# A change to a kernel

A Trainium2 kernel in raw Bass. Each change is traced through the code before it is run; then its result is given, and at the end why.

## The inputs

From the reference program:

~~~python
D_MODEL = 1024
BATCH = 1
SEQ = 1024
DEPTH = 2
DEC_BATCH = 8
DEC_SEQ = 1
PAST_LEN = 4096
PAGE_SIZE = 128
HEAD_DIM = 64
N_Q_HEADS = 8
N_KV_HEADS = 2
Q_PER_KV = N_Q_HEADS // N_KV_HEADS
ATTN_DIM = N_Q_HEADS * HEAD_DIM
KV_DIM = N_KV_HEADS * HEAD_DIM
CONV_GROUPS = 8
CONV_DIM = CONV_GROUPS * HEAD_DIM
MIX_DIM = ATTN_DIM + CONV_DIM
IN_DIM = ATTN_DIM + 2 * KV_DIM + 3 * CONV_DIM
WINDOW = 128
ATTN_BLOCK = 128
CONV_K = 3
ROPE_THETA = 10000.0
N_GROUPS = 4
EXPERTS_PER_GROUP = 8
N_EXPERTS = N_GROUPS * EXPERTS_PER_GROUP
TOP_K = 2
D_EXPERT = 512
MOE_BLOCK = 256
LN_EPS = 1e-5
DEEPNORM_ALPHA = (2 * DEPTH) ** 0.25
DEEPNORM_BETA = (8 * DEPTH) ** -0.25
kernel_name = 'hymba_swa_sinkconv_hmoe_step'
_drawn_inputs = setup_inputs
def setup_inputs(seed: int = 0) -> dict:
    key = jax.random.key(seed)
    ks = jax.random.split(key, 20)
    def nrm(k, shape, scale):
        return jax.random.normal(k, shape, jnp.float32) * scale
    buf = min(WINDOW, PAST_LEN)
    return {
        'x_prompt': nrm(ks[0], (BATCH, SEQ, D_MODEL), 1.0),
        'x_sample': nrm(ks[1], (DEC_BATCH, DEC_SEQ, D_MODEL), 1.0),
        'cache_k_win': nrm(ks[2], (DEPTH, DEC_BATCH, buf, N_KV_HEADS, HEAD_DIM), 1.0),
        'cache_v_win': nrm(ks[3], (DEPTH, DEC_BATCH, buf, N_KV_HEADS, HEAD_DIM), 1.0),
        'state_conv': nrm(ks[4], (DEPTH, DEC_BATCH, CONV_K - 1, CONV_DIM), 1.0),
        'w_in': nrm(ks[5], (DEPTH, D_MODEL, IN_DIM), D_MODEL ** -0.5),
        'w_o': nrm(ks[6], (DEPTH, MIX_DIM, D_MODEL), MIX_DIM ** -0.5 * DEEPNORM_BETA),
        'attn_sinks': nrm(ks[7], (DEPTH, N_Q_HEADS), 0.5),
        'conv_w': nrm(ks[8], (DEPTH, CONV_K, CONV_DIM), CONV_K ** -0.5),
        'ln1_g': 1.0 + nrm(ks[9], (DEPTH, D_MODEL), 0.02),
        'ln1_b': nrm(ks[10], (DEPTH, D_MODEL), 0.02),
        'w_router_group': nrm(ks[11], (DEPTH, D_MODEL, N_GROUPS), D_MODEL ** -0.5),
        'b_router_group': nrm(ks[12], (DEPTH, N_GROUPS), 0.01),
        'w_router_expert': nrm(ks[13], (DEPTH, D_MODEL, N_EXPERTS), D_MODEL ** -0.5),
        'b_router_expert': nrm(ks[14], (DEPTH, N_EXPERTS), 0.01),
        'w_gate': nrm(ks[15], (DEPTH, N_EXPERTS, D_MODEL, D_EXPERT), D_MODEL ** -0.5),
        'w_up': nrm(ks[16], (DEPTH, N_EXPERTS, D_MODEL, D_EXPERT), D_MODEL ** -0.5),
        'w_down': nrm(ks[17], (DEPTH, N_EXPERTS, D_EXPERT, D_MODEL), D_EXPERT ** -0.5 * DEEPNORM_BETA),
        'ln2_g': 1.0 + nrm(ks[18], (DEPTH, D_MODEL), 0.02),
        'ln2_b': nrm(ks[19], (DEPTH, D_MODEL), 0.02),
    }
def setup_inputs(seed=0):
    import zlib
    import numpy as np
    out = dict(_drawn_inputs(seed))
    spreads = {}
    factors = {'attn_sinks': 42.527, 'b_router_expert': 16.948, 'b_router_group': 8.0}
    for name, (base, spread) in spreads.items():
        noise = np.random.default_rng([zlib.crc32(name.encode()), seed]).standard_normal(out[name].shape)
        drawn = base * np.exp(spread * noise) if base else spread * noise
        out[name] = __import__('jax').numpy.asarray(drawn.astype(out[name].dtype))
    for name, factor in factors.items():
        out[name] = (out[name] * factor).astype(out[name].dtype)
    return out
~~~

## The kernel

This version passes the check below. Parts that the changes do not touch are left out, as marked.

~~~python
from contextlib import ExitStack, contextmanager
import numpy as np
import concourse.bass as bass
from concourse import mybir
F32 = mybir.dt.float32
I32 = mybir.dt.int32
ALU = mybir.AluOpType
ACT = mybir.ActivationFunctionType
AX = mybir.AxisListType
P = 128
DM = 1024
KD = DM // P
DEPTH = 2
SEQ = 1024
NS = 8
T = SEQ + NS
NB = SEQ // P
NT = NB + 1
HD, NH, NKV = 64, 8, 2
QPK = NH // NKV
NG, NE_G = 4, 8
# ... lines 22 to 24 left out
NR = NG + NE
CG = 4
NTILE = 6 + 3 * CG
CH = T // 3
NCH = 3
OVER = (2 * T) // P
FIRST = 2
WIDE = 18
NPAIR = NE - WIDE
HALF = P // 2
NBLK = NE + OVER
# ... lines 36 to 42 stand in the diff
BASE = 2
BY_POOL = ("xg_in0", "xg_in1", "sc_out0", "sc_out1", "ov_x", "ov_sc")
NONE = 4096
EARLY = NT - 2
PAST = 4096
def settle(eng, passed):
    eng.sem_inc(passed, 1)
class Steps:
# ... lines 51 to 59 left out
    def link(self, ins):
        self.mark(ins)
        self.wait()
    @contextmanager
    def loop(self, count, per):
        base, n = self.base, self.n
        if self.passed is not None:
            settle(self.eng, self.passed)
        with self.eng.Fori(0, count) as i:
            self.base, self.n = base + n + i * per, 0
            yield i
            assert self.n == per, self.n
        self.base, self.n = base, n + count * per
def build(nc, a):
    ctx = ExitStack()
    with ctx:
        def sb(name, shape, dt=F32):
            return ctx.enter_context(nc.sbuf_tensor(name, shape, dt))
        def sem(name):
            return ctx.enter_context(nc.semaphore(name))
        def ds(i, n):
            return bass.ds(i, n)
        ident = sb("ident", [P, P])
# ... lines 83 to 96 left out
        convw = sb("convw", [P, DEPTH, CG, 3])
        wr = sb("wr", [P, DEPTH, KD, NR])
        br = sb("br", [P, DEPTH, NR])
        lnp = sb("lnp", [P, 4, DM])
        mhalf = sb("mhalf", [P, 1])
# ... lines 102 to 108 stand in the diff
        gate = sb("gate", [P, 2, NT])
        token = sb("token", [P, 2, NT])
        bias_row = sb("bias_row", [P, NE])
        cols64 = sb("cols64", [64, 4])
        sample_ws = sb("sample_ws", [P, 1760])
        mixS = sb("mixS", [P, KD, NS])
# ... lines 115 to 124 left out
        sm = sb("sm", [P, 2, 5, QPK])
        rl = sb("rl", [P, NH])
        smp = sb("smp", [64, 8])
# ... lines 128 to 134 stand in the diff
            if len(shape) == 2:
                return v.rearrange("p (a b) -> p a b", a=shape[0])
            if len(shape) == 4:
                return v.rearrange("p (a b c d) -> p a b c d", a=shape[0], b=shape[1], c=shape[2])
            if len(shape) == 3:
                return v.rearrange("p (a b c) -> p a b c", a=shape[0], b=shape[1])
            return v
# ... lines 142 to 149 left out
        acc = at(28528, SEQ)
        sS = at(0, 2, QPK, 2 * P)
        pT = at(2048, 2, QPK, 2, P)
# ... lines 153 to 161 stand in the diff
            n = int(np.prod(shape))
            w = sample_ws[0:parts, off:off + n]
            return w.rearrange("p (a b) -> p a b", a=shape[0]) if len(shape) == 2 else w
        qz = ws(0, NS * 72)
        ptz = ws(576, NS * 72)
        ss = ws(1152, P + 1, parts=64)
# ... lines 168 to 172 left out
        wo = at(29552, KD, DM)
# ... lines 174 to 183 left out
        before = ws(288, NT, NE)
        total = ws(576, 2, NE)
        versus = ws(640, NE, parts=64)
        perm = ws(672, 64, parts=64)
        dplace = ws(736, NE, parts=NE)
        kcol = ws(768, 8, parts=64)
# ... lines 190 to 195 stand in the diff
        over_prod = at(2880, 2, NT, NE)
        ork = at(3456, 8, 2 * NT)
        oki = at(3600, 2 * NT).bitcast(I32)
        wg = (at(8256, KD, DE), at(0, KD, DE))
        wu = (at(12352, KD, DE), at(4096, KD, DE))
# ... lines 201 to 208 left out
        x1r = [at(32336 + 1024 * t, DM) for t in range(NB)] + [at(27496, DM, parts=NS)]
        y0 = [at(8256 + 1024 * t, DM) for t in range(NT)]
        x2 = at(16448, 2, DM)
        LN2_ORDER = [NB] + list(range(NB))
        ps = ctx.enter_context(nc.psum_tensor("ps", [P, 8, 512], F32))
        s = {n: sem(n) for n in (
# ... lines 215 to 221 stand in the diff
            "small_out", "rk_m", "rk_c", "rk_r", "rk_inv", "idx_ready", "rk_total", "rk_count", "rk_perm", "rk_order",
            "rk_found", "rk_turned", "rk_foundT", "rk_ranked", "order_ready", "ranked_ready", "rk_done",
            "ov_m", "ov_inv", "ov_idx",
            "wg_in0", "wg_in1", "wu_in0", "wu_in1", "wd_in0", "wd_in1", "xg_in0", "xg_in1", "xg_mm",
            "xg_a", "xg_d", "gu_mm", "silu", "h_ready", "dn_mm", "y_a", "y_d", "sc_out0", "sc_out1", "ht_mm", "ht_a", "ht_d",
            "dve_step", "pool_step",
            "pe_passed", "dve_passed", "pool_passed", "sp_passed", "rk_exp", "rk_soft",
            "ys_free", "ov_xin", "ov_out", "ov_w", "ov_x", "ov_col", "ov_xt", "ov_xa", "ov_gu", "ov_silu", "ov_h", "ov_dn", "ov_y", "ov_sc")}
        N_CONST = 18
        block = ctx.enter_context(nc.Block())
        SIGNALS = {
            "sync": (
                "const_in", "copied", "ident_in", *(f"l2_in{t}" for t in range(NT)), "lnp_in", "ov_w", "small_out", "smp_in", "state_in", "w_in0",
# ... lines 235 to 241 stand in the diff
                "act_ev", "ht_a", "ot_ev", "ov_silu", "ov_xa", "p_ready", "pt_ev", "rk_exp", "silu",
# ... lines 243 to 249 stand in the diff
            "gpsimd": (
                "cos_done", "gate_staged", "l2_rstd", "ln_rstd", "ov_col", "ov_out", "ov_xin", "smp_q",
                "stage_done", "state_set", "ys_free"),
# ... lines 253 to 257 left out
        def _(sp):
# ... lines 259 to 270 left out
            def x_tile(t, slot, rows):
                sp.dma_start(x2[0:rows, slot], a["x_all"][ds(t * P, rows), :]).then_inc(s[f"xin{slot}"], 16)
            sp.dma_start(ident[:], a["c_ident"]).then_inc(s["ident_in"], 16)
# ... lines 274 to 282 left out
            def w_tile(c, slot):
                sp.wait_ge(s["proj_mm"], BASE + c * NCH)
# ... lines 285 to 291 left out
            with sp.Fori(0, DEPTH) as l:
# ... lines 293 to 295 left out
                sp.dma_start(st[:], a["state"][l]).then_inc(s["state_in"], 16)
                sp.dma_start(lnp[:].rearrange("p a d -> p (a d)"), a["ln"][l].partition_broadcast(P)
# ... lines 298 to 304 stand in the diff
                        w_tile(NTILE * l + 3 * i + slot + 3, slot)
                def res_in(b, slot, rows, pos):
                    sp.wait_ge(s["ln_add"], BASE + NT * l + max(pos - 1, 0))
                    settle(sp, s["sp_passed"])
                    sp.dma_start(xres[0:rows, slot], a["y_all"][l, ds(b * P, rows), :]
                                 ).then_inc(s[f"xr_in{slot}"], 16)
                def x1_out(b, slot, rows, pos):
                    sp.wait_ge(s["x1_ready"], BASE + NT * l + pos + 1)
                    settle(sp, s["sp_passed"])
                    for dst in (a["xs1"], a["ytok"][0]):
                        sp.dma_start(dst[ds(b * P, rows), :], x1[0:rows, slot]).then_inc(s[f"x1_out{slot}"], 16)
                sp.wait_ge(s["copied"], BASE + 16)
                sp.wait_ge(s["conv_done"], BASE + (l + 1) * CG)
                sp.wait_ge(s["stage_done"], BASE + NB * l + 1)
# ... lines 319 to 337 left out
                def gate_up_in(n, slot, e):
                    sp.wait_ge(s["gu_mm"], BASE + 2 * (NE * l + n) + 2)
# ... lines 340 to 344 left out
                def down_in(n, slot, e):
                    sp.wait_ge(s["dn_mm"], BASE + NE * l + n + 1)
# ... lines 347 to 351 left out
                sp.wait_ge(s["stage_done"], BASE + NB * (l + 1))
# ... lines 353 to 382 left out
                with sp.If(sp.value_load(over[0:1, OVER:OVER + 1], min_val=0, max_val=OVER) > 0):
                    sp.wait_ge(s["dn_mm"], BASE + NE * (l + 1) + 2)
                    settle(sp, s["sp_passed"])
                    with sp.Fori(0, OVER) as o:
                        sp.wait_ge(s["ov_dn"], BASE + OVER * l + o)
# ... lines 388 to 417 left out
        def _(pe):
            raise_to_base(pe, "tensor")
            mm = nc.tensor.matmul
            tr = nc.tensor.transpose
            pe.sem_inc(s["xt_mm"], 2)
            pe.sem_inc(s["proj_mm"], 6)
            pe.sem_inc(s["wo_mm"], 2)
            pe.sem_inc(s["gu_mm"], 4)
            pe.sem_inc(s["dn_mm"], 2)
# ... lines 427 to 448 left out
            with pe.Fori(0, DEPTH) as l:
                pe.wait_ge(s["xt_a"], BASE + NT * (l + 1) + 2)
                def project(c, slot, half, turn):
                    pe.wait_ge(s[f"w_in{slot}"], BASE + 16 * (6 * l + turn + 1))
                    for ch in range(NCH):
                        pe.wait_ge(s["act_ev"], BASE + (l * NTILE + c) * NCH + ch + 1)
# ... lines 455 to 457 left out
                        last.then_inc(s["proj_mm"], 1)
                def rotate(r):
                    for ch in range(NCH):
                        i = NCH * r + ch
                        pe.wait_ge(s["act_ev"], BASE + (l * NTILE + r) * NCH + ch + 1 + 6)
# ... lines 463 to 479 left out
                def sample_probs():
# ... lines 481 to 484 left out
                    tr(ps[0:NS, 7, 128:256], zT[:, 5, SEQ:T], ident[:]).then_inc(s["smp_t"], 1)
                def sample_values():
# ... lines 487 to 489 left out
                    mm(ps[0:64, 7, 256:384], pnew, vnew, start=False, stop=True).then_inc(s["smp_o"], 1)
                def sample_turned():
                    pe.wait_ge(s["smp_sel"], BASE + l + 1)
                    settle(pe, s["pe_passed"])
                    tr(ps[0:64, 7, 384:448], osel, ident[0:64, 0:64]).then_inc(s["smp_ot"], 1)
                sample_after = {7: sample_scores, 8: sample_probs, 9: sample_values, 10: sample_turned}
                for c in range(6, NTILE):
# ... lines 497 to 540 stand in the diff
                    if rows == P:
                        pe.wait_ge(s["ot_ev"], BASE + NB * l + pos)
                    else:
# ... lines 544 to 562 left out
                def x1_transposed(pos, slot, rows):
                    m = NT * l + pos
                    pe.wait_ge(s["x1_ready"], BASE + m + 1)
                    if rows < P:
                        settle(pe, s["pe_passed"])
                    for k in range(KD):
# ... lines 569 to 609 stand in the diff
                    n = (tiles.stop - tiles.start) * NE
                    mm(ps[:, bank, 0:n], upper[:], M[:, tiles].rearrange("p t e -> p (t e)"), start=True, stop=False)
                    mm(ps[:, bank, 0:n], ones[:], before[:, tiles].rearrange("p t e -> p (t e)"), start=False, stop=True
                       ).then_inc(s["rk_c"], 1)
                def placed(part, tiles):
                    pe.wait_ge(s["rk_r"], BASE + 2 * l + part + 1)
                    for k in range(2):
                        for t in range(tiles.start, tiles.stop):
                            last = mm(ps[:, 1, 0:2 * NE], slot_of[:, k, t], block_of[:, k, t].rearrange("p q e -> p (q e)"),
                                      start=(part == 0 and k == 0 and t == 0), stop=(part == 1 and k == 1 and t == NT - 1))
# ... lines 620 to 629 stand in the diff
                mm(ps[0:64, 3, NE:NE + 1], total.rearrange("p a e -> p (a e)"), ones[:, 0:1], start=True, stop=True
                   ).then_inc(s["rk_count"], 1)
                placed(1, late)
                pe.wait_ge(s["rk_perm"], BASE + l + 1)
                settle(pe, s["pe_passed"])
                mm(ps[0:1, 3, 64:64 + NE], cols64[0:NE, 2:3], perm[0:NE, 0:NE], start=True, stop=True)
                mm(ps[:, 3, 96:96 + NE], ones[0:NE], dplace, start=True, stop=True).then_inc(s["rk_order"], 1)
                pe.wait_ge(s["rk_found"], BASE + l + 1)
                settle(pe, s["pe_passed"])
                tr(ps[0:64, 2, 128:256], found, ident[:]).then_inc(s["rk_turned"], 1)
                pe.wait_ge(s["rk_foundT"], BASE + l + 1)
                settle(pe, s["pe_passed"])
                mm(ps[:, 2, 256:320], foundT, perm, start=True, stop=True).then_inc(s["rk_ranked"], 1)
# ... lines 643 to 654 left out
                def gate_up(e, slot, turn, rows):
# ... lines 656 to 661 left out
                    for q in range(2):
# ... lines 663 to 674 left out
                        last.then_inc(s["gu_mm"], 1)
                def hidden_turned(e, rows):
# ... lines 677 to 679 left out
                    for q in range(2):
# ... lines 681 to 686 left out
                        last.then_inc(s["ht_mm"], 1)
                def down(e, slot, turn, rows):
# ... lines 689 to 705 left out
                    last.then_inc(s["dn_mm"], 1)
# ... lines 707 to 723 left out
                with pe.If(pe.value_load(over[0:1, OVER:OVER + 1], min_val=0, max_val=OVER) > 0):
# ... lines 725 to 729 left out
                    last.then_inc(s["ov_inv"], 1)
# ... lines 731 to 735 left out
                    with pe.Fori(0, OVER) as o:
# ... lines 737 to 740 left out
                        last.then_inc(s["ov_xt"], 1)
# ... lines 742 to 748 left out
                        last.then_inc(s["ov_gu"], 1)
                        pe.wait_ge(s["ov_h"], BASE + n + 1)
# ... lines 751 to 754 left out
                        last.then_inc(s["ov_dn"], 1)
                with pe.Else():
                    pe.sem_inc(s["ov_inv"], 1)
                    pe.sem_inc(s["ov_xt"], OVER)
                    pe.sem_inc(s["ov_gu"], OVER)
                    pe.sem_inc(s["ov_dn"], OVER)
# ... lines 761 to 766 left out
        def _(act):
            raise_to_base(act, "scalar")
            act.sem_inc(s["xt_a"], 2)
            act.sem_inc(s["act_ev"], 6)
# ... lines 771 to 781 left out
            with act.Fori(0, DEPTH) as l:
                def evict(c, half, dst):
                    for ch in range(NCH):
                        n = (l * NTILE + c) * NCH + ch
                        act.wait_ge(s["proj_mm"], BASE + n + 1 + 6)
                        nc.scalar.copy(dst[:, ch * CH:(ch + 1) * CH], ps[:, 3 * half + ch, 0:CH]
                                       ).then_inc(s["act_ev"], 1)
                for c in range(5):
                    act.wait_ge(s["rot_mm"], BASE + 15 * l + max(c - 1, 0) * NCH)
                    act.wait_ge(s["cos_done"], BASE + 15 * l + max(c - 1, 0) * NCH)
                    evict(c, c % 2, ztmp[:, c % 2])
                evict(5, 1, zT[:, 5])
                for c in range(6, NTILE):
                    if c % 3 == 0:
                        act.wait_ge(s["conv_done"], BASE + CG * l + c // 3 - 2)
# ... lines 797 to 801 left out
                def softmax(b):
                    n = NB * l + b
                    for h in range(NKV):
                        act.wait_ge(s["sm_ready"], BASE + 2 * n + h + 1)
# ... lines 806 to 808 left out
                        nc.scalar.activation(sm[:, h, 4], sm[:, h, 2], ACT.Exp).then_inc(s["p_ready"], 1)
                def pt_evict(b):
                    n = NB * l + b
                    act.wait_ge(s["pv_mm"], BASE + n)
                    for h in range(NKV):
                        act.wait_ge(s["pt_mm"], BASE + 2 * n + h + 1)
                        nc.scalar.copy(pT[:, h].rearrange("p j w k -> p (j w k)"),
                                       ps[:, 2 * h:2 * h + 2, :].rearrange("p a b -> p (a b)")
                                       ).then_inc(s["pt_ev"], 1)
                def x1t_evict(pos, rows):
                    m = NT * l + pos
                    act.wait_ge(s["x1t_mm"], BASE + m + 1)
                    act.wait_ge(s["rt_mm"], BASE + m)
                    nc.scalar.copy(x1T[:, 0:4, 0:rows],
# ... lines 823 to 829 stand in the diff
                def weights_exp(part, tiles):
                    act.wait_ge(s["rk_soft"], BASE + 2 * l + part + 1)
# ... lines 832 to 850 left out
                def xg_evict(e, slot, rows):
                    n = NE * l + e
                    act.wait_ge(s["xg_mm"], BASE + n + 3)
                    act.wait_ge(s["gu_mm"], BASE + 2 * n + 2)
                    nc.scalar.copy(xgT[:, slot, 0:4, 0:rows], ps[:, 0, :].rearrange("p (k t) -> p k t", k=4)[:, :, 0:rows]
                                   ).then_inc(s["xg_a"], 1)
                def silu(e, rows):
                    n = NE * l + e
                    for q in range(2):
                        act.wait_ge(s["gu_mm"], BASE + 2 * n + q + 1 + 4)
# ... lines 861 to 863 left out
                def ht_evict(e, rows):
                    n = NE * l + e
                    act.wait_ge(s["ht_mm"], BASE + 2 * n + 1)
                    nc.scalar.copy(hT[:, 0:2, 0:rows], ps[:, 4, 0:256].rearrange("p (f t) -> p f t", f=2)[:, :, 0:rows]
                                   ).then_inc(s["ht_a"], 1)
                def y_evict(e, slot, rows):
                    n = NE * l + e
                    act.wait_ge(s["dn_mm"], BASE + n + 3)
# ... lines 872 to 888 left out
                with act.If(act.value_load(over[0:1, OVER:OVER + 1], min_val=0, max_val=OVER) > 0):
                    with act.Fori(0, OVER) as o:
                        n = OVER * l + o
                        act.wait_ge(s["ov_xt"], BASE + n + 1)
                        nc.scalar.copy(xgT[:, 0].rearrange("p k t -> p (k t)"),
                                       ps[:, 0:2, :].rearrange("p a b -> p (a b)")).then_inc(s["ov_xa"], 1)
                        act.wait_ge(s["ov_gu"], BASE + n + 1)
# ... lines 896 to 907 left out
        def _(dve):
# ... lines 909 to 914 left out
            v.memset(kwin[:], 0.0).then_inc(s["init"], 1)
            v.memset(vnat[:], 0.0).then_inc(s["init"], 1)
            v.memset(logits[:], 0.0).then_inc(s["init"], 1)
# ... lines 918 to 954 left out
            with step.loop(DEPTH, STEPS_LAYER) as l:
                for r in range(5):
                    for ch in range(NCH):
# ... lines 958 to 964 left out
                        v.tensor_tensor(zT[:, r, cols], zT[:, r, cols], rot[:, i % 2], ALU.add
                                        ).then_inc(s["rope_done"], 1)
# ... lines 967 to 977 left out
                def sample_weights():
# ... lines 979 to 982 left out
                    v.tensor_scalar(diag, ident[0:64, 0:64], ssn[:, P:P + 1], None, ALU.mult).then_inc(s["smp_p"], 1)
# ... lines 984 to 988 left out
                def sample_mixed():
                    dve.wait_ge(s["smp_o"], BASE + l + 1)
                    step.link(v.tensor_scalar(osel, ps[0:64, 7, 256:256 + HD], half_mask[:, 0:1], None, ALU.mult))
# ... lines 992 to 998 stand in the diff
                    dve.wait_ge(s["act_ev"], BASE + (l * NTILE + 6 + 3 * g + 3) * NCH + 6)
                    cw = [convw[:, ds(l, 1), g, j:j + 1].rearrange("p a b -> p (a b)") for j in range(3)]
                    sug = su[:, g * NS:(g + 1) * NS, :]
                    step.mark(v.tensor_tensor(u[:, 2:SEQ + 2], cbuf[:, 0:SEQ], hbuf[:, 0:SEQ], ALU.mult))
                    step.link(v.tensor_tensor(sug[:, :, 2], cbuf[:, SEQ:T], hbuf[:, SEQ:T], ALU.mult))
# ... lines 1004 to 1012 left out
                    v.tensor_tensor(gT[:, g, SEQ:T], accs, bbuf[:, SEQ:T], ALU.mult).then_inc(s["conv_done"], 1)
# ... lines 1014 to 1019 left out
                def values(b, slot):
                    n = NB * l + b
                    dve.wait_ge(s["v_t"], BASE + n + 1)
                    dve.wait_ge(s["pv_mm"], BASE + n)
                    v.tensor_copy(vnat[:, slot], ps[:, 4, 0:P]).then_inc(s["v_ev"], 1)
                def max_of(b, mask):
                    n = NB * l + b
                    for h in range(NKV):
                        dve.wait_ge(s["s_mm"], BASE + 2 * n + h + 1)
# ... lines 1029 to 1036 left out
                        dve.sem_inc(s["sm_ready"], 1)
                def residual(pos, slot, rows, turn):
# ... lines 1039 to 1042 left out
                    if rows < P:
                        for n in range(4):
                            cols = slice(n * 256, (n + 1) * 256)
                            ins = v.scalar_tensor_tensor(t1[r, cols], xres[r, slot, cols], ALPHA,
# ... lines 1047 to 1058 left out
                    dve.wait_ge(s["ln_stat"], BASE + m + 1)
                    step.mark(v.scalar_tensor_tensor(t1[r], t1[r], mv[r, 0, 0:1], lnp[r, 0], ALU.subtract, ALU.mult))
                def scaled(pos, slot, rows, turn):
# ... lines 1062 to 1065 left out
                    dve.wait_ge(s["x1t_mm"], BASE + m - 1)
                    dve.wait_ge(s[f"x1_out{slot}"], BASE + 32 * ((5 - slot) * l + turn))
                    v.scalar_tensor_tensor(x1[r, slot], t1[r], rstd[r, 0, 0:1], lnp[r, 1], ALU.mult, ALU.add
# ... lines 1069 to 1081 stand in the diff
                    dve.wait_ge(s["rt_mm"], BASE + m)
                    v.tensor_copy(x1T[:, 4:8, 0:rows],
                                  ps[:, 7, :].rearrange("p (k t) -> p k t", k=4)[:, :, 0:rows]).then_inc(s["x1t_d"], 1)
# ... lines 1085 to 1115 stand in the diff
                def tt(out, in0, in1, o):
                    step.link(v.tensor_tensor(out, in0, in1, o))
                def ts(out, in0, c1, c2, o1, o2=ALU.bypass):
                    step.link(v.tensor_scalar(out, in0, c1, c2, o1, o2))
                def routed(tiles, part):
# ... lines 1121 to 1143 left out
                    v.tensor_tensor(g5[:, tiles, NG:NG + 1], best[:, :, 4:5], best[:, :, 2:3], ALU.subtract
                                    ).then_inc(s["rk_soft"], 1)
# ... lines 1146 to 1154 left out
                    dve.sem_inc(s["rk_m"], 1)
                def placed(tiles, part, bank):
# ... lines 1157 to 1164 left out
                    dve.wait_ge(s["rk_c"], BASE + 2 * l + part + 1)
# ... lines 1166 to 1172 left out
                    for k in range(2):
                        ins = v.tensor_tensor(slot_of[:, k, tiles], iota[:].unsqueeze(1).broadcast_to([P, n, P]),
# ... lines 1175 to 1177 left out
                    dve.sem_inc(s["rk_r"], 1)
# ... lines 1179 to 1187 left out
                dve.wait_ge(s["lg_ev"], BASE + NT * (l + 1))
# ... lines 1189 to 1194 left out
                dve.wait_ge(s["rk_count"], BASE + l + 1)
# ... lines 1196 to 1207 left out
                dve.wait_ge(s["rk_inv"], BASE + 2 * (l + 1))
# ... lines 1209 to 1213 left out
                dve.wait_ge(s["rk_order"], BASE + l + 1)
                op(v.tensor_copy(order[:], ps[0:1, 3, 64:64 + NE]))
                dve.sem_inc(s["order_ready"], 1)
                dve.wait_ge(s["rk_turned"], BASE + l + 1)
# ... lines 1218 to 1285 left out
                with dve.If(dve.value_load(over[0:1, OVER:OVER + 1], min_val=0, max_val=OVER) > 0):
                    dve.wait_ge(s["dn_mm"], BASE + NE * (l + 1) + 2)
# ... lines 1288 to 1314 left out
                    dve.wait_ge(s["ov_inv"], BASE + l + 1)
# ... lines 1316 to 1320 left out
                    with dve.Fori(0, OVER) as o:
                        n = OVER * l + o
                        dve.wait_ge(s["ov_silu"], BASE + n + 1)
                        v.tensor_tensor(hT.rearrange("p f t -> p (f t)"), ps[:, 4, :], sg, ALU.mult).then_inc(s["ov_h"], 1)
                        dve.wait_ge(s["ov_dn"], BASE + n + 1)
                        v.tensor_scalar(ys[:, 0], ps[:, 6:8, :].rearrange("p a b -> p (a b)"),
                                        gates[:, ds(o + NE, 1)], None, ALU.mult).then_inc(s["ov_y"], 1)
                with dve.Else():
# ... lines 1329 to 1331 left out
                    dve.sem_inc(s["ov_h"], OVER)
                    dve.sem_inc(s["ov_y"], OVER)
# ... lines 1334 to 1355 left out
        def _(pool):
            raise_to_base(pool, "gpsimd")
            g = nc.gpsimd
            step = Steps(pool, s["pool_step"], s["pool_passed"])
            pool.wait_ge(s["const_in"], BASE + 16 * N_CONST)
            pool.wait_ge(s["init"], BASE + 6)
            with step.loop(DEPTH, STEPS_POOL) as l:
                for r in range(5):
                    for ch in range(NCH):
                        cols = slice(ch * CH, (ch + 1) * CH)
                        pool.wait_ge(s["act_ev"], BASE + (l * NTILE + r) * NCH + ch + 1 + 6)
# ... lines 1367 to 1371 left out
                pool.wait_ge(s["rope_done"], BASE + 15 * (l + 1))
                pool.wait_ge(s["act_ev"], BASE + (l * NTILE + 6) * NCH + 6)
# ... lines 1374 to 1377 left out
                step.link(g.memset(qz, 0.0))
                for h in range(NKV):
                    ins = g.tensor_copy(
                        qz[h * HD:(h + 1) * HD].rearrange("p (b x) -> p b x", b=NS)[:, :, h * QPK:(h + 1) * QPK],
# ... lines 1382 to 1393 stand in the diff
                    step.link(g.tensor_copy(vs, zT[:, 5, ds(b * P, P)]))
                    pool.sem_inc(s["stage_done"], 1)
                def stage_gate(pos, dst, b, cols):
                    m = NT * l + pos
                    pool.wait_ge(s["wo_mm"], BASE + m + 1)
                    settle(pool, s["pool_passed"])
                    g.tensor_copy(dst, gT[:, :, ds(b * P, cols)]).then_inc(s["gate_staged"], 1)
                def inverse1(pos, rows):
                    r = slice(0, rows)
                    pool.wait_ge(s["ln_stat"], BASE + NT * l + pos + 1)
                    settle(pool, s["pool_passed"])
                    step.link(g.tensor_scalar(rstd[r, 0, 1:2], mv[r, 0, 1:2], EPS, None, ALU.add))
# ... lines 1406 to 1411 stand in the diff
                inverse1(0, NS)
                stage_gate(2, mixT[:, 1, 4:8, :], 1, P)
                inverse1(1, P)
                with step.loop(3, 2 * 4) as i:
# ... lines 1416 to 1471 left out
                with pool.If(pool.value_load(over[0:1, OVER:OVER + 1], min_val=0, max_val=OVER) > 0):
# ... lines 1473 to 1479 left out
                    with pool.Fori(0, OVER) as o:
                        n = OVER * l + o
                        sent = 16 * (OVER * before + o + 1)
                        pool.wait_ge(s["ov_xt"], BASE + n)
                        settle(pool, s["pool_passed"])
                        g.tensor_copy(gcol[:, 0:1], gidx[:, ds(o + NE, 1)]).then_inc(s["ov_col"], 1)
                        g.tensor_copy(scol[:, 0:1], gidx[:, ds(o + NE, 1)]).then_inc(s["ov_col"], 1)
# ... lines 1487 to 1493 left out
                        pool.wait_ge(s["ov_y"], BASE + n + 1)
# ... lines 1495 to 1513 left out
def kernel(**inputs):
# ... lines 1515 to 1529 left out
    pos = _np.concatenate([_np.arange(SEQ), _np.full(NS, PAST)]).astype(f32)
# ... lines 1531 to 1595 left out
~~~

## The check

Each version is built for the chip and then run in the instruction-level simulator with its race detector on. The run must end, and the outputs must be finite and agree with the reference within bounds. A version can fail by a data race, a semaphore race, a deadlock, NaN or inf, wrong values, a read of memory that it has not written, or a refusal by the build. The simulator fills memory that was never written with NaN and refuses most reads of bytes that still belong to an earlier tile.

## Change 1, to the kernel above

~~~diff
--- before.py
+++ after.py
@@ -36,7 +36,7 @@
 ALPHA = (2 * DEPTH) ** 0.25
 EPS = 1e-5
 EPS2 = EPS / ALPHA ** 2
-STEPS_LAYER = 328
+STEPS_LAYER = 344
 OVER_STEPS = 23
 STEPS_POOL = 111
 BIG = 1e30
@@ -102,7 +102,6 @@
         kwin = sb("kwin", [P, 2 * P])
         vnat = sb("vnat", [P, 2, P])
         logits = sb("logits", [P, NT, NR])
-        place_of = sb("place_of", [P, NBLK])
         gates = sb("gates", [P, NBLK])
         chosen = sb("chosen", [P, 2, NT, NE])
         rank = sb("rank", [P, 2, NT])
@@ -128,7 +127,7 @@
         su = sb("su", [P, CG * NS, 3])
         st = sb("st", [P, CG * NS, 2])
         upo = sb("upo", [P, CG, 2])
-        arena = sb("arena", [P, 40544])
+        arena = sb("arena", [P, 40960])
         def at(off, *shape, parts=P):
             n = int(np.prod(shape))
             v = arena[0:parts, off:off + n]
@@ -153,9 +152,8 @@
         mixT = at(4096, 2, KD, P)
         x1T = at(6144, KD, P)
         t1 = at(7168, DM)
-        qs = at(18576, 2, 4, P)
-        vs = at(19600, P)
-        oS = at(19728, NH * HD)
+        qs = at(39800, 2, 4, P)
+        vs = at(40824, P)
         xres = at(20240, 2, DM)
         x1 = at(22288, 2, DM)
         def ws(off, *shape, parts=P):
@@ -190,6 +188,7 @@
         found = ws(776, 64)
         foundT = ws(840, P, parts=64)
         ovs = ws(968, 6, NE)
+        place_of = ws(1160, NBLK)
         over_cmp = ws(0, OVER, NE, parts=1)
         over_slot = at(0, 2 * NT, P)
         over_block = at(2304, 2 * NT, 2, OVER)
@@ -215,7 +214,7 @@
             "const_in", "init", "copied", "ident_in", "xin0", "xin1", "xt_mm", "xt_a", "xt_d", "x2_ready", "x2_out", "l2_stat", "l2_rstd",
             *(f"l2_in{t}" for t in range(NT)), "w_in0", "w_in1", "w_in2", "proj_mm", "act_ev", "rot_mm", "rot_used",
             "cos_done", "rope_done", "conv_done", "state_in", "state_set", "stage_done", "gate_staged", "v_t", "v_ev",
-            "s_mm", "sm_ready", "p_ready", "pt_mm", "pt_ev", "pv_mm", "o_norm", "ot_mm", "ot_ev", "wo_in",
+            "s_mm", "sm_ready", "p_ready", "p_norm", "pt_mm", "pt_ev", "pv_mm", "ot_ev", "wo_in",
             "wo_mm", "xr_in0", "xr_in1", "ln_stat", "ln_rstd", "ln_add", "x1_ready",
             "x1_out0", "x1_out1", "x1t_mm", "x1t_a", "x1t_d", "rt_mm", "lg_ev", "lnp_in", "smp_in",
             "smp_q", "smp_s", "smp_max", "smp_p", "smp_n", "smp_t", "smp_pt", "smp_o", "smp_sel", "smp_ot", "smp_mix",
@@ -235,7 +234,7 @@
                 "w_in1", "w_in2", "wd_in0", "wd_in1", "wg_in0", "wg_in1", "wo_in", "wu_in0", "wu_in1", "x1_out0",
                 "x1_out1", "x2_out", "xin0", "xin1", "xr_in0", "xr_in1"),
             "tensor": (
-                "dn_mm", "gu_mm", "ht_mm", "ot_mm", "ov_dn", "ov_gu", "ov_xt", "ov_inv", "proj_mm", "rk_count", "rk_order", "rk_turned", "rk_ranked", "pt_mm", "pv_mm", "rk_c", "rk_inv",
+                "dn_mm", "gu_mm", "ht_mm", "ov_dn", "ov_gu", "ov_xt", "ov_inv", "proj_mm", "rk_count", "rk_order", "rk_turned", "rk_ranked", "pt_mm", "pv_mm", "rk_c", "rk_inv",
                 "rot_mm", "rt_mm", "s_mm", "smp_o", "smp_ot", "smp_s", "smp_t", "v_t", "wo_mm", "x1t_mm", "xg_mm",
                 "xt_mm"),
             "scalar": (
@@ -243,7 +242,7 @@
                 "smp_n", "x1t_a", "xg_a", "xt_a", "y_a"),
             "vector": (
                 "conv_done", "h_ready", "ht_d", "idx_ready", "init", "l2_stat", "x2_ready", "lg_ev", "ln_add",
-                "ln_stat", "o_norm", "ov_h", "ov_y", "rk_m", "rk_r", "rk_soft", "rope_done",
+                "ln_stat", "p_norm", "ov_h", "ov_y", "rk_m", "rk_r", "rk_soft", "rope_done",
                 "rot_used", "sm_ready", "smp_max", "smp_mix", "smp_p", "rk_total", "rk_perm", "rk_found", "rk_foundT",
                 "order_ready", "ranked_ready", "rk_done", "ov_m", "ov_idx", "smp_pt", "smp_sel", "v_ev", "x1_ready", "x1t_d", "xg_d",
                 "xt_d", "y_d"),
@@ -298,7 +297,11 @@
                              ).then_inc(s["lnp_in"], 16)
                 sp.dma_start(kTs[:, :, 0:P], a["cache_kT"][l]).then_inc(s["smp_in"], 16)
                 sp.dma_start(vS, a["cache_v"][l].rearrange("b s d -> s b d")).then_inc(s["smp_in"], 16)
-                sp.dma_start(wo, a["w_o"][l].rearrange("(k p) n -> p k n", p=P)).then_inc(s["wo_in"], 16)
+                for h in range(NKV):
+                    sp.dma_start(wo[h * HD:(h + 1) * HD, 0:4],
+                                 a["w_o"][l, h * QPK * HD:(h + 1) * QPK * HD].rearrange("(k p) n -> p k n", p=HD)
+                                 ).then_inc(s["wo_in"], 16)
+                sp.dma_start(wo[:, 4:8], a["w_o"][l, NH * HD:].rearrange("(k p) n -> p k n", p=P)).then_inc(s["wo_in"], 16)
                 settle(sp, s["sp_passed"])
                 with sp.Fori(0, NTILE // 3 - 1) as i:
                     for slot in range(3):
@@ -497,44 +500,41 @@
                     project(c, c % 3, c % 2, c // 3)
                     if c in sample_after:
                         sample_after[c]()
-                pe.wait_ge(s["wo_in"], BASE + 16 * (l + 1))
+                pe.wait_ge(s["act_ev"], BASE + (l + 1) * NTILE * NCH + 6)
+                pe.wait_ge(s["wo_in"], BASE + 48 * (l + 1))
                 pe.wait_ge(s["lnp_in"], BASE + 16 * (l + 1))
-                def values_transposed(b):
+                def values_transposed(b, routed):
                     pe.wait_ge(s["stage_done"], BASE + NB * l + b + 1)
-                    pe.wait_ge(s["o_norm"], BASE + NB * l + b)
+                    pe.wait_ge(s["lg_ev"], BASE + NT * l + routed)
                     tr(ps[:, 4, 0:P], vs, ident[:]).then_inc(s["v_t"], 1)
+                def scores(b, slot):
+                    pe.wait_ge(s["stage_done"], BASE + NB * l + b + 1)
                     pe.wait_ge(s["pt_ev"], BASE + 2 * (NB * l + b))
-                def scores(b, slot, h):
                     for j in range(QPK):
-                        last = mm(ps[:, 2 * h + j // 2, (j % 2) * 256:(j % 2) * 256 + 256],
-                                  qs[h * HD:(h + 1) * HD, slot, j], kwin[h * HD:(h + 1) * HD, :],
-                                  start=True, stop=True)
-                    last.then_inc(s["s_mm"], 1)
-                def weighted_values(b, slot):
+                        for h in range(NKV):
+                            last = mm(ps[:, 2 * h + j // 2, (j % 2) * 256:(j % 2) * 256 + 256],
+                                      qs[h * HD:(h + 1) * HD, slot, j], kwin[h * HD:(h + 1) * HD, :],
+                                      start=True, stop=True)
+                            if j == QPK - 1:
+                                last.then_inc(s["s_mm"], 1)
+                def weighted_values(b):
                     n = NB * l + b
                     for h in range(NKV):
-                        pe.wait_ge(s["p_ready"], BASE + 2 * n + h + 1)
+                        pe.wait_ge(s["p_norm"], BASE + 2 * n + h + 1)
                         for j in range(QPK):
                             for w in range(2):
                                 last = tr(ps[:, 2 * h + j // 2, (j % 2) * 256 + w * P:(j % 2) * 256 + (w + 1) * P],
                                           sS[:, h, j, w * P:(w + 1) * P], ident[:])
                         last.then_inc(s["pt_mm"], 1)
                     pe.wait_ge(s["v_ev"], BASE + n + 1)
-                    for h in range(NKV):
-                        pe.wait_ge(s["pt_ev"], BASE + 2 * n + h + 1)
-                        for j in range(QPK):
-                            c = (QPK * h + j) * HD
-                            for w in range(2):
-                                last = mm(ps[:, 4, c:c + HD], pT[:, h, j, w], vnat[:, w, h * HD:(h + 1) * HD],
-                                          start=(w == 0), stop=(w == 1))
+                    pe.wait_ge(s["ot_ev"], BASE + n)
+                    pe.wait_ge(s["pt_ev"], BASE + 2 * n + 2)
+                    settle(pe, s["pe_passed"])
+                    for w in range(2):
+                        for h in range(NKV):
+                            last = mm(ps[h * HD:(h + 1) * HD, 5, :].rearrange("p (j q) -> p j q", j=QPK),
+                                      vnat[:, w, h * HD:(h + 1) * HD], pT[:, h, :, w], start=(w == 0), stop=(w == 1))
                     last.then_inc(s["pv_mm"], 1)
-                def o_transposed(b, routed):
-                    n = NB * l + b
-                    pe.wait_ge(s["o_norm"], BASE + n + 1)
-                    pe.wait_ge(s["lg_ev"], BASE + NT * l + routed)
-                    for j in range(4):
-                        last = tr(ps[:, 5, j * P:(j + 1) * P], oS[:, j * P:(j + 1) * P], ident[:])
-                    last.then_inc(s["ot_mm"], 1)
                 def out_project(pos, mix, rows, between=()):
                     m = NT * l + pos
                     between = dict(between)
@@ -569,41 +569,36 @@
                         last = tr(ps[:, 6 + k // 4, (k % 4) * P:(k % 4) * P + rows],
                                   x1[0:rows, slot, k * P:(k + 1) * P], ident[0:rows, 0:rows])
                     last.then_inc(s["x1t_mm"], 1)
-                def route(pos, rows):
+                def route(pos, rows, staged):
                     m = NT * l + pos
                     pe.wait_ge(s["x1t_a"], BASE + m + 1)
                     pe.wait_ge(s["x1t_d"], BASE + m + 1)
+                    pe.wait_ge(s["v_ev"], BASE + NB * l + staged)
                     settle(pe, s["pe_passed"])
                     for k in range(KD):
-                        last = mm(ps[0:rows, 5, 0:NR], x1T[:, k, 0:rows], wr_l[k], start=(k == 0), stop=(k == KD - 1))
+                        last = mm(ps[0:rows, 4, P:P + NR], x1T[:, k, 0:rows], wr_l[k], start=(k == 0), stop=(k == KD - 1))
                     last.then_inc(s["rt_mm"], 1)
                 wr_l = [wr[:, ds(l, 1), k, :].rearrange("p a n -> p (a n)") for k in range(KD)]
-                values_transposed(0)
-                scores(0, 0, 0)
-                scores(0, 0, 1)
+                scores(0, 0)
+                values_transposed(0, 0)
                 out_project(0, mixS, NS)
-                weighted_values(0, 0)
-                o_transposed(0, 0)
-                values_transposed(1)
-                scores(1, 1, 0)
+                weighted_values(0)
+                values_transposed(1, 0)
+                scores(1, 1)
                 x1_transposed(0, 0, NS)
-                scores(1, 1, 1)
                 out_project(1, mixT[:, 0], P)
-                route(0, NS)
-                weighted_values(1, 1)
-                o_transposed(1, 1)
+                route(0, NS, 2)
+                weighted_values(1)
                 settle(pe, s["pe_passed"])
                 with pe.Fori(0, 3) as i:
                     for slot in range(2):
                         b = 2 * i + slot + 2
-                        values_transposed(b)
-                        scores(b, slot, 0)
+                        values_transposed(b, b - 1)
+                        scores(b, slot)
                         x1_transposed(b - 1, 1 - slot, P)
-                        scores(b, slot, 1)
                         out_project(b, mixT[:, 1 - slot], P)
-                        route(b - 1, P)
-                        weighted_values(b, slot)
-                        o_transposed(b, b)
+                        route(b - 1, P, b + 1)
+                        weighted_values(b)
                 x1_transposed(7, 1, P)
                 def ranks_within(part, bank, tiles):
                     pe.wait_ge(s["rk_m"], BASE + 2 * l + part + 1)
@@ -620,10 +615,10 @@
                     last.then_inc(s["rk_inv"], 1)
                 early, late = slice(0, EARLY), slice(EARLY, NT)
                 out_project(8, mixT[:, 1], P, ((11, lambda: ranks_within(0, 0, early)),))
-                route(7, P)
+                route(7, P, NB)
                 placed(0, early)
                 x1_transposed(8, 0, P)
-                route(8, P)
+                route(8, P, NB)
                 ranks_within(1, 2, late)
                 pe.wait_ge(s["rk_total"], BASE + l + 1)
                 mm(ps[:, 3, 0:NE], ones[:], total[:, 0], start=True, stop=True)
@@ -823,7 +818,7 @@
                                    ps[:, 6, :].rearrange("p (k t) -> p k t", k=4)[:, :, 0:rows]
                                    ).then_inc(s["x1t_a"], 1)
                 def ot_evict(b, slot):
-                    act.wait_ge(s["ot_mm"], BASE + NB * l + b + 1)
+                    act.wait_ge(s["pv_mm"], BASE + NB * l + b + 1)
                     act.wait_ge(s["wo_mm"], BASE + NT * l + b + 2)
                     nc.scalar.copy(mixT[:, slot, 0:4].rearrange("p k t -> p (k t)"), ps[:, 5, :]
                                    ).then_inc(s["ot_ev"], 1)
@@ -992,7 +987,7 @@
                     v.scalar_tensor_tensor(osel, ps[0:64, 7, 256 + HD:384], half_mask[:, 1:2], osel, ALU.mult, ALU.add
                                            ).then_inc(s["smp_sel"], 1)
                     dve.wait_ge(s["smp_ot"], BASE + l + 1)
-                    oT = ps[0:64, 7, 384:448].rearrange("p (b j two) -> p two j b", b=NS, two=2)
+                    oT = ps[0:64, 7, 384:448].rearrange("p (b two j) -> p two j b", b=NS, two=2)
                     step.mark(v.tensor_copy(mixS[0:64, 0:4], oT[:, 0]))
                     v.tensor_copy(mixS[64:128, 0:4], oT[:, 1]).then_inc(s["smp_mix"], 1)
                 def convolved(g):
@@ -1069,13 +1064,13 @@
                                            ).then_inc(s["x1_ready"], 1)
                 def normalise(b):
                     n = NB * l + b
-                    dve.wait_ge(s["pt_ev"], BASE + 2 * n + 2)
-                    dve.wait_ge(s["ot_mm"], BASE + n)
-                    step.link(v.tensor_tensor(rl[:].rearrange("p (h j) -> p h j", h=NKV), sm[:, :, 3], sm[:, :, 4], ALU.add))
-                    step.link(v.reciprocal(rl[:], rl[:]))
-                    dve.wait_ge(s["pv_mm"], BASE + n + 1)
-                    v.tensor_tensor(oS.rearrange("p (h d) -> p h d", h=NH), ps[:, 4, :].rearrange("p (h d) -> p h d", h=NH),
-                                    rl[:].unsqueeze(2).broadcast_to([P, NH, HD]), ALU.mult).then_inc(s["o_norm"], 1)
+                    for h in range(NKV):
+                        dve.wait_ge(s["p_ready"], BASE + 2 * n + h + 1)
+                        rh = rl[:, h * QPK:(h + 1) * QPK]
+                        step.link(v.tensor_tensor(rh, sm[:, h, 3], sm[:, h, 4], ALU.add))
+                        step.link(v.reciprocal(rh, rh))
+                        v.tensor_tensor(sS[:, h], sS[:, h], rh.unsqueeze(2).broadcast_to([P, QPK, 2 * P]), ALU.mult
+                                        ).then_inc(s["p_norm"], 1)
                 def x1t_evict(pos, rows):
                     m = NT * l + pos
                     dve.wait_ge(s["x1t_mm"], BASE + m + 1)
@@ -1085,31 +1080,31 @@
                 def logit(pos, rows):
                     m = NT * l + pos
                     dve.wait_ge(s["rt_mm"], BASE + m + 1)
-                    v.tensor_tensor(logits[0:rows, ds(pos, 1), :].rearrange("p a n -> p (a n)"), ps[0:rows, 5, 0:NR],
+                    v.tensor_tensor(logits[0:rows, ds(pos, 1), :].rearrange("p a n -> p (a n)"), ps[0:rows, 4, P:P + NR],
                                     br[0:rows, ds(l, 1), :].rearrange("p a n -> p (a n)"), ALU.add
                                     ).then_inc(s["lg_ev"], 1)
                 values(0, 0)
                 max_of(0, 0)
+                normalise(0)
                 residual(0, 0, NS, 0)
-                normalise(0)
                 scaled(0, 0, NS, 0)
                 values(1, 1)
                 x1t_evict(0, NS)
                 max_of(1, 2)
+                normalise(1)
                 residual(1, 1, P, 0)
                 logit(0, NS)
-                normalise(1)
                 scaled(1, 1, P, 0)
                 settle(dve, s["dve_passed"])
-                with step.loop(3, 2 * 15) as i:
+                with step.loop(3, 2 * 17) as i:
                     for slot in range(2):
                         b = 2 * i + slot + 2
                         values(b, slot)
                         x1t_evict(b - 1, P)
                         max_of(b, 1 + slot)
+                        normalise(b)
                         residual(b, slot, P, i + 1)
                         logit(b - 1, P)
-                        normalise(b)
                         scaled(b, slot, P, i + 1)
                 def op(ins):
                     step.link(ins)
@@ -1382,12 +1377,10 @@
                         zT[h * HD:(h + 1) * HD, 1:5, SEQ:T].rearrange("p j b -> p b j"))
                     step.link(ins)
                 pool.sem_inc(s["smp_q"], 1)
-                pool.wait_ge(s["conv_done"], BASE + CG * (l + 1))
-                pool.wait_ge(s["rope_done"], BASE + 15 * (l + 1))
-                pool.wait_ge(s["act_ev"], BASE + (l + 1) * NTILE * NCH + 6)
                 def stage(b, slot):
                     n = NB * l + b
                     pool.wait_ge(s["s_mm"], BASE + 2 * n)
+                    pool.wait_ge(s["v_t"], BASE + n)
                     settle(pool, s["pool_passed"])
                     step.mark(g.tensor_copy(qs[:, slot], zT[:, 1:5, ds(b * P, P)]))
                     step.mark(g.tensor_copy(kwin[:, slot * P:(slot + 1) * P], zT[:, 0, ds(b * P, P)]))
@@ -1406,6 +1399,7 @@
                     g.tensor_tensor(rstd[r, 0, 0:1], rstd[r, 0, 1:2], mhalf[r], ALU.pow).then_inc(s["ln_rstd"], 1)
                 pool.wait_ge(s["lnp_in"], BASE + 16 * (l + 1))
                 stage(0, 0)
+                pool.wait_ge(s["conv_done"], BASE + CG * (l + 1))
                 stage_gate(0, mixS[:, 4:8, :], NB, NS)
                 stage_gate(1, mixT[:, 0, 4:8, :], 0, P)
                 stage(1, 1)
~~~

### Trace

1. Hunks in order.
- `STEPS_LAYER` goes 328 to 344.
- `place_of` moves to `ws(1160, NBLK)`. The arena grows to 40960. `qs` moves to 39800 and `vs` to 40824. `oS` goes.
- Semaphores: `o_norm` and `ot_mm` go, `p_norm` comes.
- `wo` arrives by three DMAs.
- PE: new `values_transposed`, `scores` and `weighted_values`, no `o_transposed`. PV lands in bank 5 and logits in bank 4 columns 128 on.
- ACT: `ot_evict` waits `pv_mm`.
- DVE: `oT` view permuted, `normalise` rewritten on `sS`, `logit` reads bank 4, loop count 2*17.
- Pool: three waits go, `stage` waits `v_t`, and `conv_done` is waited after `stage(0, 0)`.

2. Step counts. Old `normalise` has two `step.link`; the new one has two for each of two heads, four in all. Eight blocks add 16, and 328+16=344. Per loop block, 15+2=17, as `step.loop(3, 2 * 17)` has. The loop's assertion holds.

3. Names. `p_norm` is created and listed under "vector", whose engine increments it. `v_t`, now waited by Pool, is already a tensor signal. No printed line still names `o_norm` or `ot_mm`.

4. Space. `qs` ends at 39800+1024=40824 and `vs` at 40952, under 40960. Growth is 416-48=368 words, or 1472 bytes per partition. The total cannot be formed.

5. Does the new `qs` meet other tenants? `wo` ends at 29552+8192=37744. `x1r[7]` covers 39504 to 40528 and does overlap `qs`. Its reads belong to LN2 of layer l. Layer l+1's `stage(0, 0)` follows `rope_done`, which needs projections of x from the LN2 output, so that direction is ordered. The write of `x1r[7]` against the last `scores(7)` sits in left-out lines. `x1r[0]` to `x1r[5]` overlap `wo`, so those writes at least have to come after the last output projection, later on PE than `scores(7)`. The projection scratch addresses are left out too and stay open.

6. `place_of`: NBLK=32+16=48, words 1160 to 1208, just behind `ovs` (968+192=1160). It overlaps `ss` (1152 to 1281), a sample-phase buffer. The sample phase ends before routing of the same layer: `smp_mix` feeds `mixS`. The next layer's `ss` needs projections of this layer's output. Its writer and readers are left out.

7. Early staging. `stage(0, 0)` reads `zT[:, 0:6]`. Retained are `rope_done` 15*(l+1) and `act_ev` (l*NTILE+6)*NCH+6, covering rows 0..4 and row 5. Its outputs are `qs`, `kwin` and `vs`. PE scores could hit projection banks 0..5, but PE now waits `act_ev` at (l+1)*NTILE*NCH+6. `stage_gate` writes `mixT` only after `conv_done` CG*(l+1). For g=3 DVE waits `(l*NTILE + 18) * NCH + 6`, which is all evictions since NTILE=18, so the removed Pool `act_ev` wait is implied. SP's `stage_done` +1 wait sits beside its own `conv_done` wait, which implies the same.

8. Staging reuse. `scores(0, 0)` now precedes `values_transposed(0, 0)`, so `s_mm` alone no longer proves `vs` was read. For n=1, `s_mm`>=2 frees the old `kwin` slot and `v_t`>=1 frees `vs`. At n=2 and n=7 the values are 4 with 2, and 14 with 7. No cycle: PE issues both for n-1 before wanting stage n.

9. Scores. j outer, h inner: h=0 writes banks 0,1 and h=1 writes 2,3. The row tiles at partitions 0 and 64 hit different banks, so the different-row-tile hazard stated by the Trainium skill's "PSUM — Partial Sum Buffer" is not met. The `s_mm` increments come at j=3 for h=0, then h=1. DVE starting on banks 0,1 meets only the write to bank 3. `pt_ev` 2n protects the previous contents.

10. `normalise`. It waits `p_ready` 2n+h+1, the last softmax instruction, so the sums `sm[:, h, 3]` and sink `sm[:, h, 4]` exist. Both rl steps are linked, so the multiply reads a finished reciprocal. Shapes: `sS[:, h]` is [128,4,256] and `rh` broadcasts to the same; both are in SBUF and start at partition 0. PE transposes wait `p_norm` 2n+h+1. ACT can overwrite `sS` for b+1 only after `sm_ready`, then `s_mm`, then `pt_ev`, then `pt_mm`, each behind `p_norm`. The same chain protects `sm`.

11. PV. The stationary operand `vnat[:, w, h*64:]` is 128x64 and the moving one is `pT[:, h, :, w]` [128,4,128], 512 columns, one bank. The output starts at partition 0 or 64. The order is w0h0 start, w0h1 start, w1h0, w1h1. Could the second start clear the first group's bits? The Trainium skill's "PSUM — Partial Sum Buffer" confines clearing to the written quadrants: 0,1 against 2,3. The sums survive. `pv_mm` is on the last matmul. From b=1 on, bank 5's prior reader is covered by `ot_ev`>=n: 1 at b=1, 7 at b=7. `out_project(b)` already demanded that value, so no new cycle.

12. Head layout. Bank 5 holds partition h*64+d, column block j: head 4h+j. `wo[h*HD:..., 0:4]` takes rows h*256+k*64+p: the same head with k=j. `wo[:, 4:8]` takes rows 512 on, the convolution part. Sample columns are b*8+h*4+j by `qz`'s `h * QPK` placement, and `(b two j)` gives `two`=h. All three agree. DMA count 3*16=48 per layer matches `BASE + 48 * (l + 1)`, a full total.

13. Bank 4 is shared by v transposes and logits. `values_transposed(1, 0)`: `values(0)` was read, because `weighted_values(0)` waited `v_ev` 1. `route(0, NS, 2)`: `v_ev`>=2. b=2: waits `lg_ev` 1, then `route(1, P, 3)` waits `v_ev` 3. b=7: `lg_ev` 6, then `route(6, P, 8)`. Every v write follows the last logit read, and every route follows the last value read. Could `route(7)` overtake `logit(6)`, since o_transposed's `lg_ev` wait left? `route(7)` waits `x1t_d` 8, whose DVE copy is queued behind `logit(6)`; the Trainium skill's "PSUM — Partial Sum Buffer" gives VectorE a strict FIFO queue. `route(8)` follows `logit(7)` through the left-out tail, whose order is not visible.

14. Deadlock walk. Block 0: Pool stages, PE scores and transposes v, DVE values, max, normalise after ACT softmax. PE's `out_project(0)` needs `mixS`, already produced, then `weighted_values(0)`. Block b: DVE `values(b)` needs `pv_mm` b, issued before v_t(b). `normalise(b)` needs scores(b), issued before `x1_transposed(b-1)` and `out_project(b)`. `residual(b)` then follows. `lg_ev` b-1 needs `logit(b-2)`, whose route was issued one block earlier. ACT's order is left out, but `ot_evict` needs only the PV and `wo_mm` b+2, where 2 is the initial offset. No circular wait appears.

15. Weighing. Arithmetic, head permutation, counts and bank handoffs agree. The riskiest new access is the shared bank 4, closed by `pe.wait_ge(s["v_ev"], BASE + NB * l + staged)` together with the `lg_ev` wait. Remaining doubt is hidden tenants at 39800 and 1160 in early or overlapped phases, where a data race would be first. The forecast is a pass.

Verdict before the run: it passes the check (chance of passing: 83 in 100).

### Result

The version passed the check. It also gave the right result on a Trainium2 chip.

## Why change 1 passed

A near version failed with a data race:

~~~text
RaceCondition: Single-core race (core 0)
READ(kwin) without proper synchronization with prior op WRITE(kwin) which is Pool instruction #28, but this READ is only synchronized with Pool instructions through #26.
Prior Instruction I-6250 :  PL TensorCopy out=[dt.float32@kwin_set:[[256, 128], [1, 128]]] in=[dt.float32@arena_set+8256:[[40960, 128], [1, 128]]]  update:S[pool_step]++1
Current Instruction I-1816 :  PE Matmult wait:S[pt_ev]>=R[PE_tmp_1813] out=[dt.float32@ps_set:[[4096, 128], [1, 256]]] in=[dt.float32@kwin_set:[[256, 64], [1, 256]], dt.float32@arena_set+39800:[[40960, 64], [1, 128]]] start_tensor_calc=True stop_tensor_calc=True tile_size=(64, 128) tile_position=(0, 0) 
~~~

From that version to this one:

~~~diff
--- before.py
+++ after.py
@@ -509,4 +509,5 @@
                     tr(ps[:, 4, 0:P], vs, ident[:]).then_inc(s["v_t"], 1)
                 def scores(b, slot):
+                    pe.wait_ge(s["stage_done"], BASE + NB * l + b + 1)
                     pe.wait_ge(s["pt_ev"], BASE + 2 * (NB * l + b))
                     for j in range(QPK):
@@ -1380,4 +1381,5 @@
                     n = NB * l + b
                     pool.wait_ge(s["s_mm"], BASE + 2 * n)
+                    pool.wait_ge(s["v_t"], BASE + n)
                     settle(pool, s["pool_passed"])
                     step.mark(g.tensor_copy(qs[:, slot], zT[:, 1:5, ds(b * P, P)]))
~~~

The easiest break is the first read of staged keys. Change 1 issues `scores(0, 0)` before `values_transposed(0, 0)`; for every later block `values_transposed` still comes first. In the kernel before it, `values_transposed` came first, and its `stage_done` wait also covered the scores behind it on PE. After the swap, that wait comes too late for the matmuls reading `kwin` and `qs`. The new line in `scores`, `pe.wait_ge(s["stage_done"], BASE + NB * l + b + 1)`, restores it: Pool adds to `stage_done` only after the linked copy of `vs`, behind the marked copies of `qs` and `kwin`.

The near version lacked that line, and also the `v_t` wait in `stage`, which guards the reuse of `vs` and is not what the message reports. Its message names the pair: Pool copy I-6250 writing `kwin`, Pool instruction #28, and PE matmul I-1816, which reads `kwin` and arena 39800, the new `qs`, carrying only `pt_ev`, with Pool known through #26. `pt_ev` counts ACT's copies out of PSUM and says nothing of the staging. The block is likely `stage(0, 0)` with `scores(0, 0)`, where `BASE + 2 * (NB * l + b)` asks only the initial value in layer 0.

The deciding rule comes from code and message: an operand written on Pool needs a PE wait on a count raised after that write. The Trainium skill's big-picture page says the same of engines, which synchronize only through semaphores. The near version on a chip: not run.

The trace in hindsight. The forecast was right. Nothing singled out the deciding line: step 9 cites only `pt_ev` before the scores, and step 14 says "Pool stages, PE scores" without quoting the `stage_done` wait now inside `scores`. Step 15 ranks bank 4 as the riskiest access; its waits do hold, with `lg_ev` 1 and `v_ev` 3 at b=2, and 6 and 8 at b=7. Steps 5, 6, 13 and 14 rested partly on left-out lines: the tenants at 39800 and 1160, the tail after `route(7)`, and ACT's order. The pass settles those doubts for the checked run; the chip run gave a right result, which does not prove every order.

To carry over. When two consumers on one engine swap order, check that the one now first still stands behind a wait on the producer of every operand it reads, its own or an earlier one on that engine, since it may have relied on a wait inside the other.
